# A change to a kernel

A Trainium2 kernel in raw Bass. Each change is traced through the code before it is run; then its result is given, and at the end why.

## The inputs

From the reference program:

~~~python
D_MODEL = 1024
BATCH = 1
SEQ = 1024
DEPTH = 1
DEC_BATCH = 8
DEC_SEQ = 1
PAST_LEN = 8192
PAGE_SIZE = 128
D_MLSTM = D_MODEL // 2
N_HEADS = 4
DK = D_MLSTM // N_HEADS
DV = DK
CHUNK = 128
D_CONV = D_MODEL - D_MLSTM
CONV_W = 31
D_IN = 4 * D_MLSTM + 2 * N_HEADS + 2 * D_CONV
N_GROUPS = 4
EXP_PER_GROUP = 8
N_EXPERTS = N_GROUPS * EXP_PER_GROUP
TOP_K = 2
D_EXPERT = 256
EPS = 1e-6
kernel_name = "hymba_mlstm_conformer_hiermoe_step"
_drawn_inputs = setup_inputs
def setup_inputs(seed: int = 0) -> dict:
    key = jax.random.key(seed)
    ks = jax.random.split(key, 32)
    f32 = jnp.float32
    def nrm(k, shape, scale):
        return jax.random.normal(k, shape, f32) * scale
    return {
        "x_prompt": nrm(ks[0], (BATCH, SEQ, D_MODEL), 1.0),
        "x_sample": nrm(ks[1], (DEC_BATCH, DEC_SEQ, D_MODEL), 1.0),
        "c_prompt": nrm(ks[2], (BATCH, D_MODEL), 1.0),
        "c_sample": nrm(ks[3], (DEC_BATCH, D_MODEL), 1.0),
        "state_mlstm_C": nrm(ks[4], (DEPTH, DEC_BATCH, N_HEADS, DK, DV), 0.1),
        "state_mlstm_n": nrm(ks[5], (DEPTH, DEC_BATCH, N_HEADS, DK), 0.1),
        "state_mlstm_m": nrm(ks[6], (DEPTH, DEC_BATCH, N_HEADS), 1.0),
        "cache_conv": nrm(ks[7], (DEPTH, DEC_BATCH, CONV_W - 1, D_CONV), 0.5),
        "w_ada": nrm(ks[8], (DEPTH, D_MODEL, 6 * D_MODEL), 0.5 * D_MODEL ** -0.5),
        "b_ada": nrm(ks[9], (DEPTH, 6 * D_MODEL), 0.02),
        "norm1_g": 1.0 + nrm(ks[10], (DEPTH, D_MODEL), 0.05),
        "w_in": nrm(ks[11], (DEPTH, D_MODEL, D_IN), D_MODEL ** -0.5),
        "b_igate": nrm(ks[12], (DEPTH, N_HEADS), 0.1),
        "b_fgate": 3.0 + nrm(ks[13], (DEPTH, N_HEADS), 0.5),
        "mh_norm_g": 1.0 + nrm(ks[14], (DEPTH, N_HEADS, DV), 0.05),
        "w_dw": nrm(ks[15], (DEPTH, CONV_W, 1, D_CONV), CONV_W ** -0.5),
        "b_dw": nrm(ks[16], (DEPTH, D_CONV), 0.02),
        "conv_ln_g": 1.0 + nrm(ks[17], (DEPTH, D_CONV), 0.05),
        "conv_ln_b": nrm(ks[18], (DEPTH, D_CONV), 0.02),
        "w_out": nrm(ks[19], (DEPTH, D_MODEL, D_MODEL), D_MODEL ** -0.5),
        "norm2_g": 1.0 + nrm(ks[20], (DEPTH, D_MODEL), 0.05),
        "w_grp_router": nrm(ks[21], (DEPTH, D_MODEL, N_GROUPS), D_MODEL ** -0.5),
        "b_grp_router": nrm(ks[22], (DEPTH, N_GROUPS), 0.01),
        "w_exp_router": nrm(ks[23], (DEPTH, D_MODEL, N_EXPERTS), D_MODEL ** -0.5),
        "b_exp_router": nrm(ks[24], (DEPTH, N_EXPERTS), 0.01),
        "w_gate": nrm(ks[25], (DEPTH, N_EXPERTS, D_MODEL, D_EXPERT), D_MODEL ** -0.5),
        "w_up": nrm(ks[26], (DEPTH, N_EXPERTS, D_MODEL, D_EXPERT), D_MODEL ** -0.5),
        "w_down": nrm(ks[27], (DEPTH, N_EXPERTS, D_EXPERT, D_MODEL), D_EXPERT ** -0.5),
        "final_g": 1.0 + nrm(ks[28], (D_MODEL,), 0.05),
    }
def setup_inputs(seed=0):
    import zlib
    import numpy as np
    out = dict(_drawn_inputs(seed))
    spreads = {}
    factors = {'mh_norm_g': 5.838,
     'b_dw': 6.632,
     'conv_ln_g': 6.049,
     'conv_ln_b': 8.0,
     'norm2_g': 3.067,
     'b_grp_router': 8.0,
     'b_exp_router': 8.0}
    for name, (base, spread) in spreads.items():
        noise = np.random.default_rng([zlib.crc32(name.encode()), seed]).standard_normal(out[name].shape)
        drawn = base * np.exp(spread * noise) if base else spread * noise
        out[name] = __import__('jax').numpy.asarray(drawn.astype(out[name].dtype))
    for name, factor in factors.items():
        out[name] = (out[name] * factor).astype(out[name].dtype)
    return out
~~~

## The kernel

This version passes the check below. Parts that the changes do not touch are left out, as marked.

~~~python
from contextlib import ExitStack
import concourse.bass as bass
from concourse import mybir
F32 = mybir.dt.float32
F32R = mybir.dt.float32r
BF16 = mybir.dt.bfloat16
I32 = mybir.dt.int32
ALU = mybir.AluOpType
ACT = mybir.ActivationFunctionType
AXX = mybir.AxisListType.X
P = 128
D = 1024
KD = D // P
T = 1024
NC_ = T // P
S = 8
NT = NC_ + 1
NTOK = T + S
TW = NTOK // 3
H = 4
DH = 128
CB = 4
CW = 31
PAD = CW - 1
ZW = PAD + T + S
SC = PAD + T
# ... lines 27 to 31 left out
U0, GB0, Q0, K0, V0, O0 = 0, 4, 8, 12, 16, 20
NZ = 24
# ... lines 34 to 40 left out
LNEXP = "natural_log_exp_and_others"
# ... lines 42 to 47 left out
AG = 2048
NAG = 6 * D // AG
MB = 6 * D // P
STEPS = {
    "PE": (
        "c9T_ps vT_ps gates_ps rowsT_ps cT_ps tails_ps cmean_ps mean_ps sumsq_ps n0T_ps vtok_ps "
# ... lines 54 to 63 stand in the diff
}
STEP = {name: (engine, n + 1) for engine, names in STEPS.items() for n, name in enumerate(names.split())}
class Chain:
    def __init__(self, eng, sem):
        self.eng, self.sem, self.n = eng, sem, 0
    def __call__(self, ins):
# ... lines 70 to 73 left out
    def last(self, ins):
        self.n += 1
        ins.then_inc(self.sem, 1)
        return ins
    def wait(self):
        self.eng.wait_ge(self.sem, self.n)
def build(nc, x_prompt, x_sample, c_prompt, c_sample, C0, n0, m0, cache, w_ada, b_ada, norm1_g, w_in,
# ... lines 81 to 90 left out
    with ExitStack() as ctx:
        sems = {}
        def sem(name):
            if name not in sems:
                sems[name] = ctx.enter_context(nc.semaphore(name))
            return sems[name]
        def step(name):
            return sem("steps_" + STEP[name][0])
        def after(name):
            return STEP[name][1]
# ... lines 101 to 103 left out
        def mark():
            marks_used[0] += 1
            return marks[0:1, marks_used[0] - 1:marks_used[0]]
        def sb(scope, name, shape, dt=F32):
            return scope.enter_context(nc.sbuf_tensor(name, shape, dt))
        def both(scope, raw, lo, shape):
            place = ExitStack()
            first = sb(place, raw, shape)
# ... lines 112 to 114 left out
        ps = ctx.enter_context(nc.psum_tensor("ps", [P, 8, 512], F32))
        marks = sb(ctx, "marks", [1, 64])
        ident = sb(ctx, "ident", [P, P])
        ones = sb(ctx, "ones", [P, P])
# ... lines 119 to 121 left out
        epst = sb(ctx, "epst", [P, 1])
# ... lines 123 to 150 left out
        csq = sb(st1, "csq", [P, CB, S])
# ... lines 152 to 191 left out
        bcv = sb(st1, "bcv", [P, 3, D])
        sm = sb(st1, "sm", [P, 12, S * H])
# ... lines 194 to 207 left out
        h2 = sb(st1, "h2", [P, D])
        h2T = sb(st1, "h2T", [P, KD, P])
        crstd = sb(st1, "crstd", [P, NTOK])
# ... lines 211 to 265 left out
        def store_tile(sp, t):
# ... lines 267 to 269 left out
            sp.dma_start(h2_dram[t * P:t * P + rows[t], :], h2[0:rows[t], :]).then_inc(sem("h2_out"), 16)
        def bc(ap, n):
            return ap.broadcast_to([P, H, n])
        def hb(ap):
            return ap.rearrange("p (h b) -> p h b", h=H)
        MEAN, YB, BB = 6, 6, (6, 0)
        cT = z[:, O0 + 2, 0:CB * S * CW].rearrange("p (k b w) -> p k b w", k=CB, b=S)
        cprod = z[:, O0 + 3, 0:CB * S * CW].rearrange("p (k b w) -> p k b w", k=CB, b=S)
# ... lines 278 to 283 stand in the diff
            return ident[0:n, h:h + 1].broadcast_to([n, P])
        def gate_rows(dve, chain):
            dve.wait_ge(sem("gates_ready"), 2)
            dve.wait_ge(step("softplus_ready"), after("softplus_ready"))
            chain(dve.scalar_tensor_tensor(out=gf[:, :], in0=gf[:, :], scalar=0.0, in1=gt[:, :], op0=ALU.min,
                                           op1=ALU.subtract))
            chain.last(dve.tensor_tensor_scan(mrow[:, 0:T], gf[:, 0:T], gi[:, 0:T], 0.0, ALU.add, ALU.max))
# ... lines 291 to 296 left out
            chain(dve.tensor_copy(mprev[:, 1:NC_], mrow[:, P - 1:T - 1:P]))
            chain(dve.tensor_tensor(negM[:, :], brow[:, 0:T], mrow[:, 0:T], ALU.subtract))
            chain.last(dve.tensor_tensor(rows_[0:H, :].rearrange("h (c t) -> h c t", c=NC_),
                                         negM[:, :].rearrange("h (c t) -> h c t", c=NC_),
                                         mprev[:, :].rearrange("h (c o) -> h c o", o=1).broadcast_to([H, NC_, P]), ALU.add))
            chain(dve.tensor_tensor(gt[:, 0:T], gi[:, 0:T], brow[:, 0:T], ALU.subtract))
            chain.last(dve.tensor_copy(rows_[32:32 + H, :], gt[:, 0:T]))
            chain.last(dve.tensor_copy(rows_[64:64 + H, :], mrow[:, 0:T]))
            dve.wait_ge(sem("late_in"), 64)
            chain(dve.tensor_tensor(srow[:, 1, :], gf[:, T:NTOK], m0t[:, :], ALU.add))
            chain(dve.tensor_tensor(mrow[:, T:NTOK], srow[:, 1, :], gi[:, T:NTOK], ALU.max))
            chain.last(dve.tensor_tensor(srow[:, 1, :], srow[:, 1, :], mrow[:, T:NTOK], ALU.subtract))
            chain.last(dve.tensor_tensor(srow[:, 0, :], gi[:, T:NTOK], mrow[:, T:NTOK], ALU.subtract))
            chain.last(dve.tensor_scalar(srow[:, 2, :], mrow[:, T:NTOK], -1.0, None, ALU.mult))
            chain.wait()
            dve.memset(mark(), 0.0).then_inc(step("rows_in"), 1)
        def act_rest(act, chain):
            def signal(name):
                chain.wait()
# ... lines 316 to 332 stand in the diff
                act.activation(out, ps[0:n, BB[k]:BB[k] + 2, :].rearrange("p b n -> p (b n)"), ACT.Copy)\
                   .then_inc(sem("bcv_ready"), 1)
            def c0_scale(c):
                for b in (2 * c - 2, 2 * c - 1):
                    for h in range(H):
                        act.activation(c0(b, h), c0(b, h), ACT.Copy, scale=sB[:, h, 1, b:b + 1])\
                           .then_inc(sem("c0_scaled"), 1)
            def tile_stats(i, n):
                act.wait_ge(sem("x2_ready"), i + 1)
                b = i % 2
                over = z[0:n, K0:O0, PAD + min(i, NC_ - 1) * P:PAD + (min(i, NC_ - 1) + 1) * P]
                chain(act.activation(over, x2[0:n, b, :].rearrange("p (k n) -> p k n", k=KD), ACT.Square,
                                     accum_out=ssq[0:n, b, 0:1]))
                chain(act.activation(ssq[0:n, b, 1:2], ssq[0:n, b, 0:1], ACT.Ln, bias=epst[0:n, :], scale=1.0 / D))
                act.activation(ssq[0:n, b, 1:2], ssq[0:n, b, 1:2], ACT.Exp, scale=-0.5).then_inc(sem("rstd_ready"), 1)
# ... lines 348 to 361 left out
            def values(c):
# ... lines 363 to 365 left out
                act.activation(vaug[:, :, 0:DH], ps[:, 3, :].rearrange("p (h d) -> p h d", h=H), ACT.Copy)\
                   .then_inc(sem("vaug_ready"), 1)
            def from_state(c):
                act.wait_ge(sem("n2_ps"), c + 1)
                if c:
                    act.wait_ge(sem("num_ready"), c)
                for h in range(H):
                    act.activation(n2s[:, h, :], ps[:, h // 2, (h % 2) * VA:(h % 2) * VA + VA], ACT.Copy,
                                   scale=rowsT[:, c, h:h + 1]).then_inc(sem("n2_ready"), 1)
            def head_rstd(c):
# ... lines 376 to 399 stand in the diff
                    act.wait_ge(step("svar_ps"), after("svar_ps"))
                    act.activation(ntok[:, :], ps[0:S * H, 5, 128:128 + DH], ACT.Copy).then_inc(step("nnew_ready"), 1)
                    chain(act.activation(sm[:, 8, :], ps[:, 5, 0:S * H], ACT.Ln, bias=epst[:, :], scale=1.0 / DH))
                    act.activation(sm[:, 8, :], sm[:, 8, :], ACT.Exp, scale=-0.5).then_inc(step("srstd_ready"), 1)
                if c <= 4:
                    c0_scale(c)
                from_state(c)
                tile_stats(c - 1, P)
            tile_h2T(NC_ - 3, P)
            broadcast(1, 0, bcs(0))
            head_rstd(NC_ - 1)
            broadcast(1, 1, bcs(1))
            broadcast(1, 2, bcs(2))
# ... lines 413 to 418 left out
        def rows_turned(dve, chain):
# ... lines 420 to 426 left out
            dve.memset(mark(), 0.0).then_inc(step("sB_ready"), 1)
        def centre(dve, a, b, src):
            zc = z[:, GB0:GB0 + CB, :]
# ... lines 430 to 432 left out
        def sample_conv(dve, chain):
# ... lines 434 to 440 left out
            dve.memset(mark(), 0.0).then_inc(step("cT_copied"), 1)
            for b in range(CB):
                chain.last(dve.tensor_tensor(cprod[:, b, :, :], cT[:, b, :, :],
                                             wdT[:, b:b + 1, :].broadcast_to([P, S, CW]), ALU.mult))
            chain.wait()
            chain(dve.tensor_reduce(zs, cprod[:, :, :, :], AXX, ALU.add))
            chain(dve.tensor_tensor(zs, zs, vT[:, VB:VB + CB].rearrange("p (b o) -> p b o", o=1).broadcast_to([P, CB, S]), ALU.add))
            dve.memset(mark(), 0.0).then_inc(step("conv_sum"), 1)
        def out_gate(dve, chain, h):
            dve.wait_ge(sem("z_evac"), 2 + O0 + h + 1)
            chain.last(dve.tensor_scalar(z[:, O0 + h, PAD:ZW], z[:, O0 + h, PAD:ZW], vT[:, VM + h:VM + h + 1], None, ALU.mult))
        def dve_rest(dve, chain):
            def signal(name):
                chain.wait()
                dve.memset(mark(), 0.0).then_inc(step(name) if name in STEP else sem(name), 1)
            zc = z[:, GB0:GB0 + CB, :]
            dve.wait_ge(step("mean_ps"), after("mean_ps"))
            for k in range(2):
# ... lines 459 to 465 stand in the diff
            signal("caug_ready")
            out_gate(dve, chain, 3)
            chain.last(dve.memset(oh[:, :, :, :], 0.0))
            chain.last(dve.memset(posc[:, :, :], 0.0))
            chain.last(dve.memset(mx[:, :, :], 0.0))
            chain.last(dve.memset(steps[:, 0:1], 0.0))
            chain.last(dve.memset(left[:, :], float(NOTOK)))
            q, k, v = (z[:, o:o + H, SC:ZW] for o in (Q0, K0, V0))
            w_, ai, em = (sB[:, :, f, :] for f in range(3))
            def sample_norm():
                dve.wait_ge(step("n0T_ps"), after("n0T_ps"))
                n0v = ps[:, 0, 0:S * H].rearrange("p (b h) -> p h b", h=H)
                chain.last(dve.tensor_tensor(hb(sm[:, 0, :]), q, k, ALU.mult))
                chain.last(dve.tensor_tensor(hb(sm[:, 1, :]), n0v, q, ALU.mult))
                chain.last(dve.tensor_copy(hb(sm[:, 2, :]), n0v))
                chain(dve.scalar_tensor_tensor(out=hb(sm[:, 9, :]), in0=k, scalar=QK, in1=w_, op0=ALU.mult, op1=ALU.mult))
                chain(dve.tensor_tensor(hb(sm[:, 10, :]), hb(sm[:, 2, :]), ai, ALU.mult))
                chain(dve.tensor_tensor(sm[:, 11, :].rearrange("p (b h) -> p h b", h=H), hb(sm[:, 10, :]),
                                        hb(sm[:, 9, :]), ALU.add))
                signal("snew_ready")
            def sample_heads():
                dve.wait_ge(step("qc_ps"), after("qc_ps"))
                dots = ps[:, 5, 64:128].rearrange("p (f h b) -> p f h b", f=2, h=H)
# ... lines 489 to 495 stand in the diff
                                               op0=ALU.mult, op1=ALU.max))
                chain(dve.tensor_tensor(hb(sm[:, 4, :]), hb(sm[:, 4, :]), em, ALU.max))
                chain.last(dve.reciprocal(sm[:, 5, :], sm[:, 4, :]))
                chain(dve.tensor_tensor(sm[:, 6, :], sm[:, 6, :], sm[:, 7, :], ALU.add))
                chain(dve.tensor_tensor(sm[:, 6, :], sm[:, 6, :], sm[:, 5, :], ALU.mult))
                signal("sh_ready")
            def sample_centre():
                dve.wait_ge(step("smean_ps"), after("smean_ps"))
                chain(dve.scalar_tensor_tensor(out=sm[:, 6, :], in0=ps[:, 5, 0:32], scalar=-1.0 / DH, in1=sm[:, 6, :],
                                               op0=ALU.mult, op1=ALU.add))
                chain(dve.tensor_tensor(sm[:, 7, :], sm[:, 6, :], sm[:, 6, :], ALU.mult))
                signal("ssq_ready")
            def sample_feats():
                dve.wait_ge(step("srstd_ready"), after("srstd_ready"))
                chain(dve.tensor_tensor(sm[:, 6, :], sm[:, 6, :], sm[:, 8, :], ALU.mult))
# ... lines 511 to 521 left out
            def tile_x2(i, n):
# ... lines 523 to 526 left out
                if i == 0:
                    dve.wait_ge(sem("bcv_ready"), 3)
                elif i == NC_:
                    dve.wait_ge(sem("bcv_ready"), 6)
# ... lines 531 to 543 left out
            def slot_read(k):
# ... lines 545 to 562 left out
                dve.memset(mark(), 0.0).then_inc(sem("slot_read"), 1)
# ... lines 564 to 593 left out
            def scores(c):
# ... lines 595 to 602 left out
                    dve.wait_ge(sem("kv_ps"), c)
                dve.scalar_tensor_tensor(out=kw[:, :, :], in0=ps[:, 2, :].rearrange("p (h t) -> p h t", h=H), scalar=QK,
                                         in1=bc(wx[:, :, P - 1:P], DH), op0=ALU.mult, op1=ALU.mult).then_inc(sem("kw_ready"), 1)
            def state(c):
                dve.wait_ge(sem("kv_ps"), c + 1)
                for h in range(H):
# ... lines 609 to 620 stand in the diff
                chain(dve.tensor_tensor(lst[:, 0, :], lst[:, 0, :], rowsT[:, c, 64:64 + H], ALU.max))
                chain(dve.reciprocal(lst[:, 1, :], lst[:, 0, :]))
                if c:
                    dve.wait_ge(sem("hT_ps"), c)
                chain(dve.tensor_tensor(hn[:, :, :], num[:, :, 0:DH],
                                        bc(lst[:, 1, :].rearrange("p (h o) -> p h o", o=1), DH), ALU.mult))
                for h in range(H):
                    chain.last(dve.bn_stats(bst[:, h, :], hn[:, h, :]))
                chain.wait()
                for h in range(H):
                    chain.last(dve.bn_aggr(bag[:, h, :], bst[:, h, :]))
                signal("var_ready")
                chain(dve.tensor_tensor(hn[:, :, :], hn[:, :, :], bc(bag[:, :, 0:1], DH), ALU.subtract))
            def head_scale(c):
                dve.wait_ge(sem("hrstd_ready"), c + 1)
                dve.tensor_tensor(hn[:, :, :], hn[:, :, :], bc(lst[:, 3, :].rearrange("p (h o) -> p h o", o=1), DH),
                                  ALU.mult).then_inc(sem("hn_ready"), 1)
            def feats(c):
                zo = z[:, O0:O0 + H, PAD + c * P:PAD + (c + 1) * P]
# ... lines 640 to 667 stand in the diff
                if c >= 3:
                    slot_read(c - 3)
                if c >= 2:
                    tile_h2(c - 2, P)
                if c >= 3:
# ... lines 673 to 678 stand in the diff
            head_scale(NC_ - 1)
            feats(NC_ - 1)
            slot_read(NC_ - 3)
            tile_h2(NC_ - 2, P)
            routed(NC_ - 3)
# ... lines 684 to 704 left out
        def channel_sums(pe, out, rhs):
            for b in range(CB):
                mm = pe.matmul(out, ones[:, :], rhs(b), start=(b == 0), stop=(b == CB - 1))
            return mm
        def conv_tails(pe):
            pe.wait_ge(step("cT_copied"), after("cT_copied"))
            for b in range(CB):
                mm = pe.transpose(ps[0:PAD + S, 7, b * P:(b + 1) * P], z[:, U0 + b, T:ZW], ident[:, :])
            mm.then_inc(step("tails_ps"), 1)
            pe.wait_ge(step("conv_sum"), after("conv_sum"))
            channel_sums(pe, ps[:, 6, 0:S], lambda b: z[:, GB0 + b, SC:ZW]).then_inc(step("cmean_ps"), 1)
        def conv_mean(pe):
            pe.wait_ge(step("csum_ready"), after("csum_ready"))
            pe.wait_ge(sem("tails_ready"), 1)
            for k in range(2):
                mm = pe.matmul(ps[:, MEAN + k, :], ones[:, :], z[:, U0, 512 * k:512 * (k + 1)], start=True, stop=True)
# ... lines 721 to 730 stand in the diff
                for q in range(KD):
                    if k == 0:
                        rows_in_ = src[:, at + q, 0:1].broadcast_to([P, P])
                        mm = pe.transpose(ps[:, BB[0] + q // 4, (q % 4) * P:(q % 4 + 1) * P], rows_in_, ident[:, :])
                    else:
                        mm = pe.transpose(ps[0:S, BB[1] + q // 4, (q % 4) * P:(q % 4 + 1) * P], src[:, at + q, 1:9], ident[:, :])
                mm.then_inc(sem("bcv_ps"), 1)
            def inputs(c):
                tok = slice(PAD + c * P, PAD + (c + 1) * P)
                pe.matmul(ps[:, 1, :], identb[:, :], causal[:, :].rearrange("p (o n) -> p o n", o=1).broadcast_to([P, H, P]),
                          start=True, stop=False, skip_group_check=True)
                for h in range(H):
                    mm = pe.matmul(ps[:, 1, h * P:(h + 1) * P], on_all(h, H), negM[:, c * P:(c + 1) * P], start=False,
                                   stop=(h == H - 1), skip_group_check=True)
# ... lines 745 to 750 left out
                if c == 0:
                    pe.wait_ge(sem("z_evac"), NZ + 2)
# ... lines 753 to 769 left out
            def state(c):
                pe.wait_ge(sem("vaug_ready"), c + 1)
                pe.wait_ge(sem("kw_ready"), c + 1)
                for h in range(H):
                    mm = pe.matmul(ps[:, 2 + h // 2, (h % 2) * VA:(h % 2) * VA + VA], kw[:, h, :], vaug[:, h, :],
                                   start=True, stop=True)
                mm.then_inc(sem("kv_ps"), 1)
            def numerator(c):
                for h in range(H):
                    mm = pe.matmul(ps[:, 4 + h // 2, (h % 2) * VA:(h % 2) * VA + VA], sT[:, h, :], vaug[:, h, :],
                                   start=True, stop=True)
                mm.then_inc(sem("num_ps"), 1)
            def heads_turned(c):
                pe.wait_ge(sem("hn_ready"), c + 1)
                for h in range(H):
                    mm = pe.transpose(ps[:, 4, h * P:(h + 1) * P], hn[:, h, :], ident[:, :])
                mm.then_inc(sem("hT_ps"), 1)
# ... lines 787 to 794 left out
            def out_conv(i):
                if i == 0:
                    pe.wait_ge(sem("wout_in"), 32)
                    pe.wait_ge(step("conv_done"), after("conv_done"))
                    pe.wait_ge(sem("bcv_ready"), 3)
# ... lines 800 to 840 left out
            def slot(k):
# ... lines 842 to 846 left out
                    mm = rank(k - 1, rows[k - 1])
                if k == NT:
                    mm = counts()
                if k >= 2:
                    mm = listed(k - 2, rows[k - 2])
# ... lines 852 to 896 stand in the diff
                    pe.transpose(ps[0:S * H, 5, 128:128 + DH], sm[:, 11, :], ident[:, :]).then_inc(step("nnew_ps"), 1)
                    pe.matmul(ps[:, 5, 0:32], ones[:, :], sm[:, 7, :], start=True, stop=True).then_inc(step("svar_ps"), 1)
# ... lines 899 to 904 stand in the diff
                    pe.wait_ge(step("ssq_ready"), after("ssq_ready"))
                elif c == 2:
                    pe.wait_ge(step("srstd_ready"), after("srstd_ready"))
                else:
                    pe.wait_ge(sem("slot_read"), c - 2)
                numerator(c)
# ... lines 911 to 920 left out
            pe.wait_ge(sem("bcv_ready"), 4)
# ... lines 922 to 925 left out
            pe.wait_ge(sem("bcv_ready"), 5)
# ... lines 927 to 929 left out
            pe.wait_ge(step("feats_ready"), after("feats_ready"))
            pe.wait_ge(sem("bcv_ready"), 6)
# ... lines 932 to 953 left out
        def moe_loads(sp):
# ... lines 955 to 961 left out
            sp.dma_start(fgb[:, :], final_g.rearrange("(o n) -> o n", o=1).broadcast_to([P, D])).then_inc(sem("fg_in"), 16)
# ... lines 963 to 1012 left out
        def moe_pool(pool, chain):
            pool.wait_ge(step("mlstm_done"), after("mlstm_done"))
            pool.memset(xg[:, :, :], 0.0).then_inc(sem("xg_zero"), 1)
            def gather(b, at):
                pool.indirect_dma_start(out=xg[:, b, :], out_offset=None, in_=h2_dram,
                                        in_offset=bass.IndirectOffsetOnAxis(ap=at, axis=0),
                                        bounds_check=NTOK - 1, oob_is_err=False).then_inc(sem(f"xg_in{b}"), 16)
# ... lines 1020 to 1023 left out
            def scatter(b, at):
                pool.indirect_dma_start(out=ye_dram, in_=ysb[:, b, :], in_offset=None,
                                        out_offset=bass.IndirectOffsetOnAxis(ap=at, axis=0),
                                        bounds_check=2 * NTOK - 1, oob_is_err=False).then_inc(sem(f"ye_out{b}"), 16)
# ... lines 1028 to 1041 left out
            def late_scatter(e, b, passes, free):
# ... lines 1043 to 1046 left out
                pool.tensor_tensor(passed[0:1, 1:2], ones[0:1, 0:1], ones[0:1, 0:1], ALU.add).then_inc(sem("scur_ready"), 1)
# ... lines 1048 to 1050 left out
            with pool.Fori(QUADS, QUADS + MORE) as r:
                with pool.If(nq + QUADS > r):
                    for q in range(NS):
# ... lines 1054 to 1057 left out
                        pool.tensor_tensor(passed[0:1, 0:1], ones[0:1, 0:1], ones[0:1, 0:1], ALU.add)                            .then_inc(sem("gcur_ready"), 1)
# ... lines 1059 to 1068 left out
        def moe_act(act, chain):
            def e_hi(e, s, turn, free):
                if free is not None:
                    act.wait_ge(sem("gu_ps"), free)
                for i in range(2):
                    act.wait_ge(sem(f"{'gu'[i]}_in{s}"), turn)
                    act.activation(ehi[:, s % 2, i, :, :], eraw[:, s, i, :, :], ACT.Copy).then_inc(sem("ehi_ready"), 1)
            def d_hi(e, s, turn, free):
# ... lines 1077 to 1079 left out
                act.activation(dhi[:, s % 2, :, :], draw[:, s, :, :], ACT.Copy).then_inc(sem("dhi_ready"), 1)
# ... lines 1081 to 1145 left out
            def weighted(i):
# ... lines 1147 to 1151 left out
                act.activation(ps[0:m, 2 * b:2 * b + 2, :].rearrange("p a n -> p (a n)"), y12[0:m, t, 0, :], ACT.Copy,
                               scale=wts[0:m, 0, t:t + 1]).then_inc(sem("ya_ready"), 1)
            def scaled(i):
# ... lines 1155 to 1157 left out
                act.activation(of[0:m, t, :], of[0:m, t, :], ACT.Copy, scale=ssq[0:m, b, 1:2]).then_inc(sem("of_ready"), 1)
            act.wait_ge(sem("g2b_ready"), 2)
            weighted(0)
            for i, t in enumerate(FINAL):
# ... lines 1162 to 1167 left out
                act.activation(ssq[0:m, b, 1:2], ssq[0:m, b, 1:2], ACT.Exp, scale=-0.5).then_inc(sem("rf_ready"), 1)
                if i:
                    scaled(i - 1)
        def moe_dve(dve, chain):
            def signal(name):
                chain.wait()
                dve.memset(mark(), 0.0).then_inc(step(name) if name in STEP else sem(name), 1)
# ... lines 1175 to 1275 left out
            dve.memset(mark(), 0.0).then_inc(step("experts_done"), 1)
# ... lines 1277 to 1359 left out
        def _(sp):
            def load(dst, src, s):
                sp.dma_start(dst, src).then_inc(sem(s), 16)
# ... lines 1363 to 1404 left out
            load(m_p.rearrange("(h o) -> h o", o=1), mrow[:, T - 1:T], "m_out")
            load(m_s.rearrange("b h -> h b"), mrow[:, T:NTOK], "m_out")
            with sp.Fori(CROUNDS + 2, SPLITS) as m:
                for u in range(2):
                    w_in_load(m, u, -512 * CROUNDS)
# ... lines 1410 to 1422 stand in the diff
            load(rbias[:, 0:NG], b_grp.rearrange("(o n) -> o n", o=1).broadcast_to([P, NG]), "wr_in")
            load(rbias[:, NG:NR], b_er.rearrange("(o n) -> o n", o=1).broadcast_to([P, NE]), "wr_in")
            for t in range(NT):
                b = t % 2
                if t == NC_ - 2:
                    sp.wait_ge(sem("cnew_ready"), S * H)
                    for i in range(4):
                        load(C_s[2 * i:2 * i + 2].rearrange("b h d e -> d (b h) e"),
                             z[:, U0 + i, 0:8 * DH].rearrange("p (x e) -> p x e", x=8), "c_out")
# ... lines 1432 to 1434 left out
                load(x2[0:rows[t], b, :], x_d[t], f"row_in{b}")
                if t >= 1:
                    store_tile(sp, t - 1)
                if t == 3:
                    sp.wait_ge(step("nnew_ready"), after("nnew_ready"))
                    load(n_s.rearrange("b h d -> (b h) d"), ntok[:, :], "out_done")
            store_tile(sp, NT - 1)
            sp.wait_ge(step("mlstm_done"), after("mlstm_done"))
# ... lines 1443 to 1446 left out
        def _(pool):
            chain = Chain(pool, sem("pool_chain"))
            pool.memset(ident[:, :], 0.0).then_inc(sem("pool_chain"), 1)
            pool.memset(identb[:, :], 0.0).then_inc(sem("pool_chain"), 1)
            pool.memset(causal[:, :], 0.0).then_inc(sem("pool_chain"), 1)
            pool.memset(ones[:, :], 1.0).then_inc(sem("pool_chain"), 1)
# ... lines 1453 to 1471 left out
            pool.memset(mark(), 0.0).then_inc(step("gate_zeroed"), 1)
# ... lines 1473 to 1479 left out
        def _(act):
            chain = Chain(act, sem("act_chain"))
            act.wait_ge(sem("c_in"), 32)
            act.activation(c9[:, :], c9[:, :], ACT.Silu).then_inc(step("csilu"), 1)
            act.wait_ge(step("dve_consts"), after("dve_consts"))
            act.preload_act_table_set(LNEXP)
            for t in range(NT):
# ... lines 1487 to 1492 left out
                act.activation(ssq[0:n, b, 1:2], ssq[0:n, b, 1:2], ACT.Exp, scale=-0.5).then_inc(sem("rstd_ready"), 1)
# ... lines 1494 to 1508 left out
            def evac(j):
                v = j % 2
                act.wait_ge(sem("z_done"), j + 3)
                act.activation(z[:, j, PAD:ZW].rearrange("p (c n) -> p c n", c=3), ps[:, 3 * v:3 * v + 3, 0:TW],
                               ACT.Sigmoid if GB0 <= j < Q0 or j >= O0 else ACT.Copy).then_inc(sem("z_evac"), 1)
# ... lines 1514 to 1518 left out
            for _ in range(2):
                act.activation(mark(), epst[0:1, 0:1], ACT.Copy).then_inc(sem("z_evac"), 1)
# ... lines 1521 to 1526 left out
            def h_hi(k):
                act.wait_ge(sem("hf_odd" if k % 2 else "hf_even"), k // 2 + 1)
                act.activation(hhi[:, k, :], hf[:, k, :], ACT.Copy).then_inc(sem("hhi_done"), 1)
# ... lines 1530 to 1546 left out
            act.activation(gi[:, :].rearrange("h (c n) -> h c n", c=3), ps[0:H, 0:3, 0:TW], ACT.Identity,
                           bias=bi[:, :]).then_inc(sem("gates_ready"), 1)
            chain(act.activation(gf[:, :].rearrange("h (c n) -> h c n", c=3), ps[32:32 + H, 0:3, 0:TW], ACT.Identity,
                                 bias=bf[:, :]))
            act.activation(mark(), epst[0:1, 0:1], ACT.Copy).then_inc(sem("gates_ready"), 1)
# ... lines 1552 to 1554 left out
            act.activation(gt[:, :], gt[:, :], ACT.Ln, bias=ones[0:H, 0:1]).then_inc(step("softplus_ready"), 1)
# ... lines 1556 to 1561 left out
            act.activation(mark(), epst[0:1, 0:1], ACT.Copy).then_inc(step("srow_ready"), 1)
# ... lines 1563 to 1567 left out
            act.activation(utail, ps[0:PAD + S, 7, :], ACT.Copy).then_inc(sem("tails_ready"), 1)
# ... lines 1569 to 1574 left out
            act.activation(csq[:, :, :], z[:, GB0:GB0 + CB, SC:ZW], ACT.Square).then_inc(sem("squares"), 1)
            for k in range(2):
                act.wait_ge(sem("centred"), k + 1)
                act.activation(z[:, U0:U0 + CB, 512 * k:512 * (k + 1)], z[:, GB0:GB0 + CB, PAD + 512 * k:PAD + 512 * (k + 1)],
                               ACT.Square).then_inc(sem("squares"), 1)
# ... lines 1580 to 1583 left out
        def _(dve):
            chain = Chain(dve, sem("dve_chain"))
            dve.memset(modr[:, :], 0.0).then_inc(step("modr_zero"), 1)
            dve.memset(epst[:, :], EPS).then_inc(step("dve_consts"), 1)
# ... lines 1588 to 1652 left out
            def glu(b):
                dve.wait_ge(sem("z_evac"), 2 + GB0 + b + 1)
                chain(dve.tensor_tensor(z[:, U0 + b, PAD:ZW], z[:, U0 + b, PAD:ZW], z[:, GB0 + b, PAD:ZW], ALU.mult))
            tapped = [0] * CB
            def taps(n, blocks):
                for _ in range(n):
# ... lines 1659 to 1663 left out
                    elif w < CW:
                        dve.wait_ge(sem(f"taps{b}"), w)
                        dve.scalar_tensor_tensor(
                            out=z[:, GB0 + b, PAD:SC], in0=z[:, U0 + b, w:w + T], scalar=wdT[:, b, w:w + 1],
                            in1=z[:, GB0 + b, PAD:SC], op0=ALU.mult, op1=ALU.add).then_inc(sem(f"taps{b}"), 1)
# ... lines 1669 to 1672 left out
            dve.wait_ge(sem("z_evac"), 2 + GB0 + 1)
# ... lines 1674 to 1685 left out
            for j in range(10, NZ):
# ... lines 1687 to 1701 left out
                if j == 22:
                    dve.wait_ge(step("cmean_ps"), after("cmean_ps"))
                    chain(centre(dve, SC, ZW, ps[:, 6, 0:S]))
                    dve.memset(mark(), 0.0).then_inc(step("centred_s"), 1)
# ... lines 1706 to 1714 left out
            dve.memset(mark(), 0.0).then_inc(step("csum_ready"), 1)
            dve_rest(dve, chain)
        @block.tensor
        def _(pe):
# ... lines 1719 to 1722 left out
            pe.wait_ge(step("csilu"), after("csilu"))
# ... lines 1724 to 1757 left out
            def products(whi_k, wlo_k, bank, n, lo_waits):
                for k in range(KD):
                    for i, (w, h) in enumerate(((whi_k, hhi), (wlo_k, hhi), (whi_k, hlo))):
                        first, last = k == 0 and i == 0, k == KD - 1 and i == 2
# ... lines 1762 to 1768 left out
            def project(j, u, v):
                pe.wait_ge(sem("whi_ready"), j + 1)
                pe.wait_ge(sem("wlo_ready"), j + 1)
                pe.wait_ge(sem("z_evac"), j + 1)
# ... lines 1773 to 1792 left out
            pe.wait_ge(sem("z_evac"), 4 * GROUND + 1)
# ... lines 1794 to 1796 left out
            pe.wait_ge(step("srow_ready"), after("srow_ready"))
# ... lines 1798 to 1847 left out
~~~

## The check

Each version is built for the chip and then run in the instruction-level simulator with its race detector on. The run must end, and the outputs must be finite and agree with the reference within bounds. A version can fail by a data race, a semaphore race, a deadlock, NaN or inf, wrong values, a read of memory that it has not written, or a refusal by the build. The simulator fills memory that was never written with NaN and refuses most reads of bytes that still belong to an earlier tile.

## Change 1, to the kernel above

~~~diff
--- before.py
+++ after.py
@@ -54,10 +54,10 @@
         "qc_ps smean_ps nnew_ps svar_ps"),
     "DVE": (
         "modr_zero dve_consts tables_ready c9T_ready A1_ready rows_in sB_ready cT_copied conv_sum centred_s csum_ready "
-        "conv_scaled snew_ready sh_ready ssq_ready feats_ready mlstm_done "
+        "snew_ready sh_ready ssq_ready feats_ready mlstm_done "
         "glists_ready oaddr_ready nov_ready gmax_ready ediff_ready experts_done last_ready"),
     "ACT": (
-        "csilu softplus_ready srow_ready crstd_ready conv_done vtok_ready nnew_ready srstd_ready "
+        "csilu softplus_ready srow_ready crstd_ready vtok_ready conv_done nnew_ready srstd_ready "
         "gexp_ready eexp_ready"),
     "POOL": (
         "none_ready iota_ready gate_zeroed"),
@@ -278,6 +278,10 @@
         utail = z[0:PAD + S, O0 + 1, 0:CB * P]
         def c0(b, h):
             return z[:, U0 + b // 2, ((b % 2) * H + h) * DH:((b % 2) * H + h + 1) * DH]
+        def query(h, b):
+            return h2[:, 0:H * S * S].rearrange("p (h b n) -> p h b n", h=H, b=S)[:, h, b, :]
+        QR = slice(2 * P, 3 * P)
+        CS = slice(480, 480 + S)
         def bcs(i):
             return z[0:S, U0 + i, 0:D]
         def on_all(h, n):
@@ -316,17 +320,15 @@
                 act.activation(mark(), epst[0:1, 0:1], ACT.Copy).then_inc(step(name) if name in STEP else sem(name), 1)
             def conv_rstd():
                 act.wait_ge(step("sumsq_ps"), after("sumsq_ps"))
-                chain.last(act.activation(crstd[:, T:NTOK], ps[:, 5, 0:S], ACT.Ln, bias=epst[:, :], scale=1.0 / (CB * P)))
+                chain.last(act.activation(crstd[:, T:NTOK], ps[:, 5, CS], ACT.Ln, bias=epst[:, :], scale=1.0 / (CB * P)))
                 chain(act.activation(crstd[:, 0:T], ps[:, MEAN:MEAN + 2, :].rearrange("p b n -> p (b n)"), ACT.Ln,
                                      bias=epst[:, :], scale=1.0 / (CB * P)))
                 act.activation(crstd[:, :], crstd[:, :], ACT.Exp, scale=-0.5).then_inc(step("crstd_ready"), 1)
-            def conv_swish():
-                act.wait_ge(step("conv_scaled"), after("conv_scaled"))
-                for b in range(CB):
+            def conv_swish(first, end):
+                for b in range(first, end):
+                    act.wait_ge(sem("conv_scaled"), b + 1)
                     chain.last(act.activation(z[:, GB0 + b, PAD:ZW], z[:, GB0 + b, PAD:ZW], ACT.Silu,
                                               scale=vT[:, VLG + b:VLG + b + 1], bias=vT[:, VLB + b:VLB + b + 1]))
-                signal("conv_done")
-                act.preload_act_table_set(LNEXP)
             def broadcast(k, i, out):
                 act.wait_ge(sem("bcv_ps"), 3 * k + i + 1)
                 n = (P, S)[k]
@@ -376,24 +378,25 @@
                 act.wait_ge(sem("var_ready"), c + 1)
                 chain(act.activation(lst[:, 2, :], bag[:, :, 1], ACT.Ln, bias=epst[:, :]))
                 act.activation(lst[:, 3, :], lst[:, 2, :], ACT.Exp, scale=-0.5).then_inc(sem("hrstd_ready"), 1)
+            broadcast(0, 0, bcv[:, 0, :])
             decay(0)
             values(0)
             conv_rstd()
             from_state(0)
-            broadcast(0, 0, bcv[:, 0, :])
-            conv_swish()
+            broadcast(0, 1, bcv[:, 1, :])
             act.wait_ge(step("vtok_ps"), after("vtok_ps"))
             act.activation(vtok[:, :], ps[0:S, 1, :], ACT.Copy).then_inc(step("vtok_ready"), 1)
-            head_rstd(0)
-            broadcast(0, 1, bcv[:, 1, :])
+            conv_swish(0, 1)
             broadcast(0, 2, bcv[:, 2, :])
+            conv_swish(1, CB)
+            signal("conv_done")
+            act.preload_act_table_set(LNEXP)
             for c in range(1, NC_):
                 decay(c)
                 if c >= 3:
                     tile_h2T(c - 3, P)
                 values(c)
-                if c >= 2:
-                    head_rstd(c - 1)
+                head_rstd(c - 1)
                 if c == 1:
                     act.wait_ge(step("qc_ps"), after("qc_ps"))
                 if c == 2:
@@ -459,7 +462,15 @@
                 centre(dve, PAD + 512 * k, PAD + 512 * (k + 1), ps[:, MEAN + k, :]).then_inc(sem("centred"), 1)
             chain.last(dve.memset(logits[:, :, :], 0.0))
             out_gate(dve, chain, 2)
+            for k in range(2):
+                half = slice(512 * k, 512 * (k + 1))
+                dve.wait_ge(sem("squares"), k + 2)
+                chain(dve.tensor_tensor(z[:, U0:U0 + 2, half], z[:, U0:U0 + 2, half], z[:, U0 + 2:U0 + 4, half], ALU.add))
+                dve.tensor_tensor(z[:, U0, half], z[:, U0, half], z[:, U0 + 1, half], ALU.add).then_inc(sem("squares_summed"), 1)
             dve.wait_ge(sem("z_done"), NZ + 2)
+            chain(dve.memset(h2[:, 0:3 * P], 0.0))
+            dve.tensor_copy(h2[:, 0:H * S * S].rearrange("p (h x) -> p h x", h=H)[:, :, 0:S * S:S + 1],
+                            z[:, Q0:Q0 + H, SC:ZW]).then_inc(sem("query_ready"), 1)
             chain.last(dve.memset(caug[:, :, :], 0.0))
             chain.last(dve.memset(vaug[:, :, DH:DH + 1], 1.0))
             chain.last(dve.memset(vaug[:, :, DH + 1:VA], 0.0))
@@ -489,7 +500,9 @@
                 chain.last(dve.scalar_tensor_tensor(out=hb(sm[:, 3, :]), in0=dots[:, 0], scalar=QK, in1=w_,
                                                     op0=ALU.mult, op1=ALU.mult))
                 chain.last(dve.tensor_tensor(hb(sm[:, 4, :]), dots[:, 1], ai, ALU.mult))
-                chain(dve.tensor_tensor(hb(sm[:, 6, :]), ps[:, 5, 0:32].rearrange("p (h b) -> p h b", h=H), ai, ALU.mult))
+                dve.wait_ge(sem("qcT_ps"), 1)
+                chain(dve.tensor_tensor(hb(sm[:, 6, :]),
+                                        ps[:, 5, 3 * P:4 * P].rearrange("p (h x) -> p h x", h=H)[:, :, 0:S], ai, ALU.mult))
                 chain.last(dve.tensor_tensor(hb(sm[:, 7, :]), hb(sm[:, 3, :]), v, ALU.mult))
                 chain(dve.tensor_tensor(sm[:, 4, :], sm[:, 4, :], sm[:, 3, :], ALU.add))
                 chain(dve.scalar_tensor_tensor(out=sm[:, 4, :], in0=sm[:, 4, :], scalar=-1.0, in1=sm[:, 4, :],
@@ -609,12 +622,20 @@
                     dve.scalar_tensor_tensor(out=caug[:, h, :], in0=caug[:, h, :], scalar=dec[:, h, c:c + 1],
                                              in1=ps[:, 2 + h // 2, (h % 2) * VA:(h % 2) * VA + VA],
                                              op0=ALU.mult, op1=ALU.add).then_inc(sem("caug_ready"), 1)
-            def heads(c):
+            def query_rows():
+                dve.wait_ge(sem("qcr_ps"), 1)
+                for h in range(H):
+                    dve.tensor_copy(h2[32 * h:32 * h + S, QR], ps[32 * h:32 * h + S, 5, QR]).then_inc(sem("qcr_copied"), 1)
+            def conv_scale(first, end):
+                for b in range(first, end):
+                    dve.tensor_tensor(zc[:, b, PAD:ZW], zc[:, b, PAD:ZW], crstd[:, :], ALU.mult).then_inc(sem("conv_scaled"), 1)
+            def numerators(c):
                 dve.wait_ge(sem("num_ps"), c + 1)
                 dve.wait_ge(sem("n2_ready"), 4 * (c + 1))
                 dve.tensor_tensor(num[:, :, :].rearrange("p (a h) d -> p a h d", a=2),
                                   ps[:, 4:6, 0:2 * VA].rearrange("p a (h d) -> p a h d", h=2),
                                   n2s[:, :, :].rearrange("p (a h) d -> p a h d", a=2), ALU.add).then_inc(sem("num_ready"), 1)
+            def heads(c):
                 dve.wait_ge(sem("num_ready"), c + 1)
                 chain(dve.scalar_tensor_tensor(out=lst[:, 0, :], in0=num[:, :, DH], scalar=-1.0, in1=num[:, :, DH],
                                                op0=ALU.mult, op1=ALU.max))
@@ -640,28 +661,27 @@
                 dve.wait_ge(sem("hT_ps"), c + 1)
                 dve.tensor_tensor(zo, ps[:, 4, :].rearrange("p (h t) -> p h t", h=H), zo, ALU.mult).then_inc(sem("feat_ready"), 1)
             scores(0)
+            state(0)
+            numerators(0)
             dve.wait_ge(step("crstd_ready"), after("crstd_ready"))
-            chain(dve.tensor_tensor(zc[:, :, PAD:ZW], zc[:, :, PAD:ZW],
-                                    crstd[:, :].rearrange("p (o n) -> p o n", o=1).broadcast_to([P, CB, NTOK]), ALU.mult))
-            signal("conv_scaled")
-            state(0)
+            conv_scale(0, 1)
+            sample_norm()
+            conv_scale(1, CB)
+            query_rows()
             heads(0)
-            sample_norm()
-            head_scale(0)
-            feats(0)
-            sample_heads()
             for c in range(1, NC_):
                 if c >= 2:
                     state(c - 1)
                 if 2 <= c <= 5:
                     c0_update(c - 1)
                 if c >= 2:
+                    numerators(c - 1)
                     heads(c - 1)
                 scores(c)
-                if c >= 2:
-                    head_scale(c - 1)
-                    feats(c - 1)
+                head_scale(c - 1)
+                feats(c - 1)
                 if c == 1:
+                    sample_heads()
                     sample_centre()
                 if c == 2:
                     sample_feats()
@@ -673,6 +693,7 @@
                     routed(c - 3)
                 tile_x2(c - 1, P)
             state(NC_ - 1)
+            numerators(NC_ - 1)
             heads(NC_ - 1)
             dve.wait_ge(sem("caug_ready"), 1 + H * NC_)
             dve.memset(mark(), 0.0).then_inc(step("mlstm_done"), 1)
@@ -721,10 +742,12 @@
             mm.then_inc(step("mean_ps"), 1)
         def pe_rest(pe):
             def conv_squares():
-                pe.wait_ge(sem("squares"), 3)
-                channel_sums(pe, ps[:, 5, 0:S], lambda b: csq[:, b, :])
+                pe.wait_ge(sem("squares"), 1)
+                channel_sums(pe, ps[:, 5, CS], lambda b: csq[:, b, :])
+                pe.wait_ge(sem("squares_summed"), 2)
+                pe.wait_ge(sem("bcv_ready"), 1)
                 for k in range(2):
-                    mm = channel_sums(pe, ps[:, MEAN + k, :], lambda b: z[:, U0 + b, 512 * k:512 * (k + 1)])
+                    mm = pe.matmul(ps[:, MEAN + k, :], ones[:, :], z[:, U0, 512 * k:512 * (k + 1)], start=True, stop=True)
                 mm.then_inc(step("sumsq_ps"), 1)
             def broadcast(k, i):
                 src, at = ((modT, 2 * KD), (A2, 0), (modT, 3 * KD))[i]
@@ -852,45 +875,45 @@
                 mm.then_inc(sem("lg_ps"), 1)
             def state_queries():
                 pe.wait_ge(sem("c0_in"), 64)
+                pe.wait_ge(sem("query_ready"), 1)
                 pe.wait_ge(sem("num_ready"), 1)
                 for b in range(S):
                     for h in range(H):
-                        pe.matmul(ps[:, 5, h * S + b:h * S + b + 1], c0(b, h), z[:, Q0 + h, SC + b:SC + b + 1],
-                                  start=True, stop=True)
+                        mm = pe.matmul(ps[32 * h:32 * h + S, 5, QR], query(h, b), c0(b, h),
+                                       start=(b == 0), stop=(b == S - 1), skip_group_check=True)
+                mm.then_inc(sem("qcr_ps"), 1)
+            pe.wait_ge(sem("centred"), 2)
+            broadcast(0, 0)
             pe.wait_ge(sem("z_evac"), NZ + 1)
             inputs(0)
             conv_squares()
             from_state(0)
             state(0)
+            numerator(0)
             pe.wait_ge(step("crstd_ready"), after("crstd_ready"))
-            numerator(0)
-            broadcast(0, 0)
+            broadcast(0, 1)
             pe.wait_ge(sem("n2_ready"), 4)
             pe.wait_ge(sem("n0_in"), 16)
             pe.transpose(ps[:, 0, 0:S * H], ntok[:, :], ident[0:S * H, 0:S * H]).then_inc(step("n0T_ps"), 1)
             for h in range(H):
                 mm = pe.transpose(ps[0:S, 1, h * DH:(h + 1) * DH], z[:, V0 + h, SC:ZW], ident[:, :])
             mm.then_inc(step("vtok_ps"), 1)
-            pe.wait_ge(sem("bcv_ready"), 1)
-            broadcast(0, 1)
+            pe.wait_ge(sem("bcv_ready"), 2)
+            broadcast(0, 2)
             state_queries()
-            heads_turned(0)
             pe.wait_ge(step("snew_ready"), after("snew_ready"))
             pe.matmul(ps[:, 5, 64:128], ones[:, :], sm[:, 0:2, :].rearrange("p f n -> p (f n)"), start=True, stop=True)\
               .then_inc(step("qc_ps"), 1)
-            pe.wait_ge(sem("bcv_ready"), 2)
-            broadcast(0, 2)
             for c in range(1, NC_):
                 pe.wait_ge(sem("n2_ready"), 4 * c)
                 if c == 1:
                     pe.wait_ge(step("vtok_ready"), after("vtok_ready"))
                 inputs(c)
                 out_conv(c - 1)
-                if c >= 2:
-                    heads_turned(c - 1)
+                heads_turned(c - 1)
                 if c == 1:
-                    pe.wait_ge(step("sh_ready"), after("sh_ready"))
-                    pe.matmul(ps[:, 5, 0:32], ones[:, :], sm[:, 6, :], start=True, stop=True).then_inc(step("smean_ps"), 1)
+                    pe.wait_ge(sem("qcr_copied"), H)
+                    pe.transpose(ps[:, 5, 3 * P:4 * P], h2[:, QR], ident[:, :]).then_inc(sem("qcT_ps"), 1)
                 if c == 2:
                     pe.wait_ge(sem("num_ready"), 2)
                     pe.wait_ge(step("ssq_ready"), after("ssq_ready"))
@@ -899,6 +922,9 @@
                 if c >= 3:
                     slot(c - 3)
                 out_heads(c - 1)
+                if c == 1:
+                    pe.wait_ge(step("sh_ready"), after("sh_ready"))
+                    pe.matmul(ps[:, 5, 0:32], ones[:, :], sm[:, 6, :], start=True, stop=True).then_inc(step("smean_ps"), 1)
                 from_state(c)
                 state(c)
                 if c == 1:
@@ -1410,13 +1436,17 @@
             sp.wait_ge(sem("tails_ready"), 1)
             load(conv_p, utail[0:PAD, :], "tails_out")
             load(conv_s[:, PAD - 1, :], utail[PAD:PAD + S, :], "tails_out")
+            def state_load(i):
+                load(z[:, U0 + i, 0:8 * DH].rearrange("p (x e) -> p x e", x=8),
+                     C0[2 * i:2 * i + 2].rearrange("b h d e -> d (b h) e"), "c0_in")
+            sp.wait_ge(sem("squares_summed"), 2)
+            for i in range(1, 4):
+                state_load(i)
             sp.wait_ge(sem("z_done"), NZ + 2)
             load(ntok[:, :], n0.rearrange("b h d -> (b h) d"), "n0_in")
             load(wout[:, H:KD, :], w_out[H * P:D, :].rearrange("(k p) n -> p k n", p=P), "wout_in")
             sp.wait_ge(step("sumsq_ps"), after("sumsq_ps"))
-            for i in range(4):
-                load(z[:, U0 + i, 0:8 * DH].rearrange("p (x e) -> p x e", x=8),
-                     C0[2 * i:2 * i + 2].rearrange("b h d e -> d (b h) e"), "c0_in")
+            state_load(0)
             load(wout[:, 0:H, :], w_out[0:H * P, :].rearrange("(k p) n -> p k n", p=P), "wout_in")
             load(wr[:, :, 0:NG], w_grp.rearrange("(p k) n -> p k n", p=P), "wr_in")
             load(wr[:, :, NG:NR], w_er.rearrange("(p k) n -> p k n", p=P), "wr_in")
~~~

### Trace

1. Hunks in order.
- STEPS: `conv_scaled` leaves the DVE list. In the ACT list `vtok_ready` moves ahead of `conv_done`.
- Helpers: `query` views h2 columns 0:256, `QR` = 256:384, `CS` = 480:488.
- ACT `conv_rstd` reads bank 5 at CS. `conv_swish(first, end)` waits on the plain semaphore `conv_scaled`.
- ACT opening order: broadcast(0,0) comes first, and `head_rstd(c - 1)` runs inside the loop from c = 1.
- DVE: `squares_summed` additions in z[U0..U0+3], h2 cleared, `query_ready`.
- DVE `sample_heads`: waits `qcT_ps` and reads bank 5, 384:512.
- DVE: `query_rows`, `conv_scale` and `numerators` are split out, and the opening is reordered.
- PE `conv_squares`: CS plus one matmul per half into banks 6 and 7.
- PE `state_queries`: row outputs into bank 5 QR. numerator(0) moves ahead of the `crstd_ready` wait. A transpose goes to bank 5, 384:512, and smean is later.
- SP: `state_load(1..3)` early, `state_load(0)` after `sumsq_ps`.

2. Step counts. ACT emits crstd_ready, vtok_ready, conv_done, nnew_ready, which matches the new list. DVE emits csum_ready, snew_ready, sh_ready, ssq_ready, feats_ready. PE emits sumsq_ps, n0T_ps, vtok_ps, qc_ps, smean_ps, nnew_ps, svar_ps. All match.

3. Squares. Could DVE read squares too early? `squares` rises to 1 for csq, then 2 and 3 for the halves. DVE waits k+2, so each half is squared. The first add is chained before the second, and `squares_summed` reaches 2 after both halves. PE then reads z[U0] only. SP loads U0+1..3 at 2, when their last readers are done, and U0 after `sumsq_ps`. `c0_in` still totals 64. This closes.

4. Banks 6 and 7. PE waits `centred` 2, then broadcast(0,0) writes them. ACT copies and raises `bcv_ready` to 1, and conv_squares waits for 1 before writing. ACT reads them in conv_rstd, and PE waits `crstd_ready` before broadcast(0,1). broadcast(0,2) waits `bcv_ready` 2, and out_conv(0) waits 3. This closes on those waits.

5. Query arithmetic. The zeroed h2 has diagonal entries at x = 0, 9, ..., 63 of each head's 64 columns, so query(h, b) has only column n = b filled. For b = 0..7 the accumulation gives row 32h+b = q_b against C(b,h). The starts, one per h, sit in quadrants 0 to 3. By the Trainium skill's PSUM page a first-matmul flag clears only the bank within the written quadrant, so the four interleaved groups do not clear each other. `query_rows` copies partitions 32h..32h+7, and the memset leaves the other rows of QR zero. The transpose puts value (h, b) at column 32h+b, and `[:, :, 0:S]` of x = 32 picks it. The values are right.

6. h2 reuse. The PE transpose of h2 QR waits `qcr_copied` = 4. DVE waits `qcT_ps` in sample_heads before tile_h2(0) at c = 2, so it closes. Earlier uses of h2 are in lines left out.

7. Progress. DVE opens with scores(0), state(0), numerators(0), which needs num_ps 1 and n2_ready 4. PE issues numerator(0) before waiting on ACT, and ACT raises n2_ready after conv_rstd. DVE conv_scale(0,1) then needs crstd_ready, already reached. sample_norm needs n0T_ps: PE needs only bcv_ps work, n2_ready 4 and n0_in. query_rows needs qcr_ps, after bcv_ready 2 and c0_in. ACT's broadcast(0,2) follows conv_swish(0,1), which needs only conv_scaled 1. At c = 1 PE runs inputs(1), out_conv(0), heads_turned(0). DVE scores(1) precedes head_scale(0), and ACT decay(1), values(1), head_rstd(0) precede its qc_ps wait. sh_ready needs qcT_ps, issued before PE waits sh_ready. No cycle shows.

8. Bank 5 at the start. ACT `ps[:, 5, CS]` is read once `sumsq_ps` is reached. PE after `sumsq_ps` runs from_state(0), state(0) and now `numerator(0)`, which writes banks 4 and 5 in columns 0 to 2·VA. What orders the read before that write? state(0) waits `vaug_ready` 1, raised by values(0), which ACT issues before conv_rstd, and `kw_ready` 1 from DVE. The old line `pe.wait_ge(step("crstd_ready"), ...)` stood before numerator(0) and now stands after it. from_state(0)'s body is partly left out, yet ACT's next signal after conv_rstd's own is n2_ready, which itself waits for PE's n2_ps. No printed line orders them. The columns are disjoint (480:488 against the low part), but the Trainium skill's PSUM page says two engines on one bank and quadrant collide even at disjoint columns.

9. Is there a second place? After `qcr_ps`, DVE `query_rows` reads bank 5 QR in four copies. PE's next instructions are a wait on `snew_ready` and the matmul into `ps[:, 5, 64:128]`. DVE signals snew_ready in sample_norm, before conv_scale(1, CB) and query_rows. So the matmul is not ordered against the four reads. PE writes all four quadrants of bank 5 while DVE reads each. If DVE is already waiting at `qcr_ps`, the two start nearly together.

10. A third: sample_heads reads dots at 64:128 after `qc_ps`, and only later waits `qcT_ps`. PE's transpose into bank 5, 384:512, needs only `qcr_copied`, given earlier. It follows heads_turned(0), whose result feats(0) consumes first, so the overlap is less likely in time, but nothing orders it.

11. Remaining bank 5 traffic. state_queries waits num_ready 1, so numerator(0)'s result has been read. smean waits sh_ready, and numerator(1) waits ssq_ready. CS values are consumed before 384:512 is overwritten, through crstd_ready. Byte overlap is always ordered, so only same-bank sharing is exposed.

12. Weighing. The arithmetic, counts and progress hold, and no bytes are shared without order. The remaining fault is PSUM bank sharing, first met at numerator(0) against ACT's read of CS, then at the qc matmul against query_rows. If the detector keeps to banks, as the collision rule requires, this is a race. If it compares bytes only, the version passes. The forecast leans to the bank conflict, with considerable doubt.

Verdict before the run: it fails with a data race (chance of passing: 45 in 100).

### Result

The version failed with a data race.

~~~text
PsumBankConflict: PSUM bank conflict (core 0): PE WRITE(ps) and the earlier Activation READ(ps) both use PSUM bank 5, partitions 0-31, and nothing orders them: the earlier instruction is Activation instruction #125 and engine PE is only synchronized with Activation instructions through #124.
Prior Instruction I-1449 : ACT Activation wait:S[steps_PE]>=9 out=[dt.float32@crstd_set+1024:[[1032, 128], [1, 8]]] in=[dt.float32@ps_set+3040:[[4096, 128], [1, 8]], dt.float32@epst_set:[[1, 128], [1, 1]], 0.001953125, 0] func=ActivationFunctionType.Ln  update:S[act_chain]++1
Current Instruction I-6854 :  PE Matmult out=[dt.float32@ps_set+2560:[[4096, 128], [1, 130]]] in=[dt.float32@vaug_set+260:[[520, 128], [1, 130]], dt.float32@sT_set+256:[[512, 128], [1, 128]]] start_tensor_calc=True stop_tensor_calc=True tile_size=(128, 128) tile_position=(0, 0) 
~~~

## Trying a fix

Step 8 found it: I-1449 reads CS (ps+3040, bank 5), I-6854 is numerator(0) at ps+2560, and PE is synchronized only through Activation #124, not #125. Restore the `crstd_ready` wait before numerator(0). Steps 9 and 10 name the same slip twice more; add `qcr_copied` and advance `qcT_ps`.

~~~diff
--- before.py
+++ after.py
@@ -497,9 +497,9 @@
             def sample_heads():
                 dve.wait_ge(step("qc_ps"), after("qc_ps"))
+                dve.wait_ge(sem("qcT_ps"), 1)
                 dots = ps[:, 5, 64:128].rearrange("p (f h b) -> p f h b", f=2, h=H)
                 chain.last(dve.scalar_tensor_tensor(out=hb(sm[:, 3, :]), in0=dots[:, 0], scalar=QK, in1=w_,
                                                     op0=ALU.mult, op1=ALU.mult))
                 chain.last(dve.tensor_tensor(hb(sm[:, 4, :]), dots[:, 1], ai, ALU.mult))
-                dve.wait_ge(sem("qcT_ps"), 1)
                 chain(dve.tensor_tensor(hb(sm[:, 6, :]),
                                         ps[:, 5, 3 * P:4 * P].rearrange("p (h x) -> p h x", h=H)[:, :, 0:S], ai, ALU.mult))
@@ -890,6 +890,6 @@
             from_state(0)
             state(0)
+            pe.wait_ge(step("crstd_ready"), after("crstd_ready"))
             numerator(0)
-            pe.wait_ge(step("crstd_ready"), after("crstd_ready"))
             broadcast(0, 1)
             pe.wait_ge(sem("n2_ready"), 4)
@@ -903,4 +903,5 @@
             state_queries()
             pe.wait_ge(step("snew_ready"), after("snew_ready"))
+            pe.wait_ge(sem("qcr_copied"), H)
             pe.matmul(ps[:, 5, 64:128], ones[:, :], sm[:, 0:2, :].rearrange("p f n -> p (f n)"), start=True, stop=True)\
               .then_inc(step("qc_ps"), 1)
~~~

`crstd_ready` follows the Activation read and needs only `sumsq_ps`, already issued, so numerator(0) is ordered without a cycle. `query_rows` needs only `qcr_ps`, issued before the new PE wait. The transpose follows heads_turned(0), which needs nothing from sample_heads, so the earlier `qcT_ps` wait is reachable. No count changes. The remaining risk is a hidden fault in left-out lines, such as earlier users of h2 or another shared bank; passing is more likely than not. Chance of passing: 77 in 100.

The patched version passed the check.

The run confirms that the patched version passes the check; no chip ran it. The patch cures the fault but adds more order than needed: numerator(0) again waits for the two `crstd` activations after the CS read, giving up that overlap. "needs only `sumsq_ps`" and "needs only `qcr_ps`" hold for explicit waits inside the helpers; engine order adds the helpers issued before them, `values(0)` and `sample_norm` among them. The `qcr_copied` and `qcT_ps` edits were not tested alone. The `qcr_copied` wait at c = 1 is now redundant.

## Why change 1 failed

The deciding rule comes from the Trainium skill's PSUM page: accesses by two engines to one bank and 32-partition quadrant must be ordered, even on disjoint columns. In the earlier kernel `pe.wait_ge(step("crstd_ready"), ...)` stood before the numerator, and ACT raises that step after its read. A chip would be harmed when the accesses overlap: the page gives `PSUM_COLLISION` and mostly wrong data for the reader.

The trace in hindsight. Step 8 decided it, with the right pair, bank and moved wait; it noted that the PE `from_state` body is partly left out.

Step 7 is false in "PE issues numerator(0) before waiting on ACT": PE first waits on ACT's `bcv_ready` 1 and, in `state(0)`, `vaug_ready` 1. Its list of what PE needs before `n0T_ps` also leaves out the `crstd_ready` wait, a step that ACT raises before `n2_ready`. No cycle follows from either.

The result settles step 12's doubt: the checker reports a bank conflict although the columns are disjoint. The pairs of steps 9 and 10 were not reached by the failing run. The patched version orders both: its qc matmul waits for `qcr_copied`, and `sample_heads` waits for `qcT_ps` before it reads the dots.

To carry over. When a PSUM access is added, or moved above a semaphore wait, check that every other engine's read or write of the same bank and quadrant is still ordered with it, disjoint columns included.
